# Modulated layer with recurrent and convolution branches and top-two routed experts

A Trainium2 kernel in raw Bass, and a series of changes to it. Each change is traced through the code, then its result is given.

The kernel normalises and modulates the token rows, projects them through `w_in` into recurrent and convolution branches, and projects the result back through `w_out`; a router then sends each token to two of 32 experts. SP streams weight pieces through a ring of three `piece` buffers, where `load_piece` waits on `piece_used` (or `ada1_used`) before it reuses a slot, and DVE's `release` raises `piece_used`. Weights and activations are split into a high and a low part by the scalar and vector engines, and PE adds three products of these parts into PSUM. For the experts DVE builds `tok_tab`, `id_tab` and `gate_tab` with one column per block of 128 slots; Pool gathers token rows into `x_e` and scatters `y_e` into `y_d`, first for 32 expert blocks and then for overflow blocks in pairs. Every hand-over between engines is a counted semaphore wait.

## The inputs

The reference program's inputs, by name, type and shape:

~~~text
x: float32 [1, 1024, 1024]
c: float32 [1, 1024]
ctx: float32 [1, 256, 1024]
c_ctx: float32 [1024]
ada_w: float32 [1, 1024, 6144]
ada_b: float32 [1, 6144]
norm1_g: float32 [1, 1024]
norm2_g: float32 [1, 1024]
w_in: float32 [1, 1024, 2560]
rnn_conv_w: float32 [1, 4, 512]
rnn_conv_b: float32 [1, 512]
rg_wa: float32 [1, 2, 8, 64, 64]
rg_ba: float32 [1, 2, 512]
rg_wx: float32 [1, 2, 8, 64, 64]
rg_bx: float32 [1, 2, 512]
rg_lambda: float32 [1, 2, 512]
sc_conv_w: float32 [1, 3, 512]
w_out: float32 [1, 1024, 1024]
router_group_w: float32 [1, 1024, 4]
router_group_b: float32 [1, 4]
router_exp_w: float32 [1, 1024, 32]
router_exp_b: float32 [1, 32]
exp_w_gate: float32 [1, 32, 1024, 512]
exp_w_up: float32 [1, 32, 1024, 512]
exp_w_down: float32 [1, 32, 512, 1024]
final_norm_g: float32 [1024]
~~~

## The kernel

This version passes the check below. Parts that the changes do not touch are left out, as marked.

~~~python
from contextlib import ExitStack
import numpy as np
import concourse.bass as bass
from concourse import mybir
F32 = mybir.dt.float32
F32R = mybir.dt.float32r
I32 = mybir.dt.int32
U32 = mybir.dt.uint32
ACT = mybir.ActivationFunctionType
ALU = mybir.AluOpType
AX = mybir.AxisListType.X
P = 128
D = 1024
KT = D // P
SEQ, CTX = 1024, 256
NT = SEQ // P
NTC = NT + CTX // P
GRID_W = 64
TAPS, CTAPS = 4, 3
CT = 512 // P
RG_C = 8.0
EPS = 1e-6
NG, EPG, NE = 4, 8, 32
FF = 512
FT = FF // P
TOPK = 2
NOVF = (TOPK * SEQ) // P
NB = NE + NOVF + 2
NONE = 4096
LAT = CTX + 3
XC = LAT + SEQ
XR = XC + TAPS - 1
PIECE = 256
RING = 3
RAW, SPLIT = 6, 4
CHUNK = 4096
UNIT = CHUNK // 2
ROWS = {}
# ... lines 39 to 43 left out
NROWS = _at
def order(text):
    steps = []
    for word in text.split():
        name = word.rstrip("0123456789.")
        steps.append((name, *(int(n) for n in word[len(name):].split("."))))
    return steps
ACT_ORDER = order("""
# ... lines 52 to 55 left out
DVE_ORDER = order("""
# ... lines 57 to 62 left out
    def __init__(self, eng, sem):
        self.eng, self.sem, self.n = eng, sem, 0
    def did(self, instruction):
        instruction.then_inc(self.sem, 1)
        self.n = self.n + 1
    def wait(self):
        if self.n:
            self.eng.wait_ge(self.sem, self.n)
class Block:
    def __init__(self, n, half, par):
        self.n, self.half, self.par = n, half, par
class Chunk:
    def __init__(self, n, slot, turn):
        self.n, self.slot, self.turn = n, slot, turn
def layer(nc, A, out):
    ctx = ExitStack()
    with ctx:
        def sem(name):
            return ctx.enter_context(nc.semaphore(name))
        top = {"at": (nc.sbuf_base + 63) // 64 * 64}
        def place(name, shape, dt, at):
            return nc.alloc_sbuf_tensor_at(name, shape, dt, offset=at)
        def const(name, shape, dt=F32):
            n = int(np.prod(shape[1:])) * 4
            t = place(name, shape, dt, top["at"])
            top["at"] += (n + 31) // 32 * 32
            return t
        K = 1024
# ... lines 91 to 94 left out
        prm = const("prm", [P, P])
        prmT = const("prmT", [P, NROWS])
        silu_c = const("silu_c", [P, 2 * KT])
        mod_a = const("mod_a", [P, 2, KT])
        mod_s = const("mod_s", [P, 2, KT])
        q8 = const("q8", [P, 2 * CT])
        nq8 = const("nq8", [P, 2 * CT])
        spt = const("spt", [P, 5, 2 * CT])
        ssq = const("ssq", [P, 16])
        std = const("std", [P, 16])
        rstd = const("rstd", [P, 16])
        w_route = const("w_route", [P, KT, NG + NE])
        b_route = const("b_route", [1, NG + NE])
        adab2 = const("adab2", [16, PIECE])
        eps = const("eps", [P, 1])
        marks = const("marks", [P, 4])
        ones_e = const("ones_e", [P, NE])
        tok_id = const("tok_id", [P, TOPK, NT])
        tok_tab = const("tok_tab", [P, NB + 1], I32)
        id_tab = const("id_tab", [P, NB + 1], I32)
        gate_tab = const("gate_tab", [P, NB])
        ovf_exp = const("ovf_exp", [P, NOVF], I32)
        n_ovf = const("n_ovf", [P, 1], I32)
        tok_now = [const(f"tok_now{i}", [P, 1], I32) for i in range(2)]
        id_now = [const(f"id_now{i}", [P, 1], I32) for i in range(2)]
        gate_now = [const(f"gate_now{i}", [P, 1]) for i in range(2)]
        aH = (top["at"] + 63) // 64 * 64
        aY = aH + 80 * K
        aT = aY + 64 * K
        aWR = aT + 16 * K
        aWS = aWR + 24 * K
        assert aWS + 16 * K <= nc.sbuf_usable_end, (aWS + 16 * K, nc.sbuf_usable_end)
        h_hi = place("h_hi", [P, KT, SEQ], F32R, aH)
        h_lo = place("h_lo", [P, KT, SEQ], F32R, aH + 32 * K)
        hc_hi = place("hc_hi", [P, KT, CTX], F32R, aH + 64 * K)
        hc_lo = place("hc_lo", [P, KT, CTX], F32R, aH + 72 * K)
        x_all = place("x_all", [P, NTC, D], F32, aY)
        h_tmp = place("h_tmp", [P, 2, 512], F32, aT)
        piece = [place(f"piece{i}", [P, KT, PIECE], F32, aWR + 8 * K * i) for i in range(RING)]
        ws_hi = [place(f"ws_hi{i}", [P, KT, P], F32R, aWS + 8 * K * i) for i in range(2)]
        ws_lo = [place(f"ws_lo{i}", [P, KT, P], F32R, aWS + 8 * K * i + 4 * K) for i in range(2)]
        y_hi = [place(f"y_hi{i}", [P, SEQ], F32R, aY + 4 * K * i + (16 * K if i >= 4 else 0)) for i in range(8)]
        y_lo = [place(f"y_lo{i}", [P, SEQ], F32R, aY + 16 * K + 4 * K * i + (16 * K if i >= 4 else 0)) for i in range(8)]
        aR = aY + 32 * K
        gate_w = place("gate_w", [P, CT, 4, P], F32, aR)
# ... lines 140 to 148 left out
        assert r_end <= aT + 12 * K
        gelu_g = [place("gelu_g0", [P, SEQ], F32, aY + 12 * K), place("gelu_g1", [P, SEQ], F32, aY + 28 * K)]
        conv_u = [place(f"conv_u{i}", [P, SEQ], F32, aT + 12 * K * (1 - i)) for i in range(2)]
        conv_y = [place(f"conv_y{i}", [P, SEQ], F32, aT + 4 * K + 4 * K * i) for i in range(2)]
        wo_hi = place("wo_hi", [P, KT, D], F32R, aH)
        wo_lo = place("wo_lo", [P, KT, D], F32R, aH + 32 * K)
        rows = place("rows", [P, 4, D], F32, aH + 64 * K)
        x_in = [place(f"x_in{i}", [P, D], F32, aWS + 8 * K * i) for i in range(2)]
        x1 = [place(f"x1_{i}", [P, D], F32, aWS + 8 * K * i + 4 * K) for i in range(2)]
        norm2 = place("norm2", [P, D], F32, aT + 4 * K)
        m_row = [place(f"m_row{i}", [P, D], F32, aT + 4 * K * i) for i in range(2)]
        mT = [place(f"mT{i}", [P, KT, P], F32, aT + 8 * K + 4 * K * i) for i in range(2)]
        slot_hot = place("slot_hot", [P, 16, P], F32, aWR + 16 * K)
        rt = {"at": aWS}
        def tmp(name, shape, dt=F32):
            t = place(name, shape, dt, rt["at"])
            rt["at"] += (int(np.prod(shape[1:])) * 4 + 31) // 32 * 32
            assert rt["at"] <= aWS + 16 * K
            return t
# ... lines 168 to 185 left out
        rank = tmp("rank", [P, TOPK, NT])
        rank_i = tmp("rank_i", [P, TOPK, NT], I32)
        bq_i = tmp("bq_i", [P, TOPK, NT], I32)
        s_i = tmp("s_i", [P, TOPK, NT], I32)
        bq = tmp("bq", [P, TOPK, NT])
        s_f = tmp("s_f", [P, TOPK, NT])
        ov_k = tmp("ov_k", [P, TOPK, NT])
        blk_k = tmp("blk_k", [P, TOPK, NT])
        cnt = tmp("cnt", [P, NE])
        cnt_i = tmp("cnt_i", [P, NE], I32)
        extra = tmp("extra", [P, NE])
        incl = tmp("incl", [P, NE])
        excl = tmp("excl", [P, NE])
        ov_f = tmp("ov_f", [P, NOVF])
        slots_f = tmp("slots_f", [P, 2, NB])
        slot_v = tmp("slot_v", [P, NB])
        blk_hot = place("blk_hot", [P, TOPK * NT, 2, NB], F32, aY)
        ovf_c = place("ovf_c", [P, NOVF, NE], F32, aY + 8 * K)
        raw_at = [aWR] + [aH + 16 * K * i for i in range(5)]
# ... lines 205 to 217 left out
        main = ctx.enter_context(nc.psum_tensor("main", [P, 2, 1024], F32))
        lat = ctx.enter_context(nc.psum_tensor("lat", [P, 2, 512], F32))
        b6 = ctx.enter_context(nc.psum_tensor("b6", [P, 512], F32))
        b7 = ctx.enter_context(nc.psum_tensor("b7", [P, 512], F32))
        x1_d = nc.dram_tensor("x1_d", [SEQ, D], F32, kind="Internal").ap()
        m_d = nc.dram_tensor("m_d", [SEQ, D], F32, kind="Internal").ap()
        y_d = nc.dram_tensor("y_d", [TOPK * SEQ, D], F32, kind="Internal").ap()
        g2_d = nc.dram_tensor("g2_d", [1, D], F32, kind="Internal").ap()
# ... lines 226 to 236 left out
        S = {n: sem(n) for n in names}
# ... lines 238 to 262 left out
        N_MAIN = len(what)
        what_index = {w: n for n, w in enumerate(what)}
        def piece_src(kind, i):
            if kind == "ada1":
                return ada[:, :, PIECE * i:PIECE * (i + 1)]
            if kind == "ada2":
                return ada[:, :, 2 * D + PIECE * i:2 * D + PIECE * (i + 1)]
            if kind == "w":
                return w_in[:, :, w_col[i]:w_col[i] + PIECE]
            return w_out[:, 2 * i:2 * i + 2, :]
        def piece_dst(n):
            kind, _ = kinds[n]
            t = piece[n % RING]
            return t[:] if kind != "wo" else t[:].rearrange("p j n -> p (j n)").rearrange("p (j n) -> p j n", j=2)
        def piece_wait(eng, n):
            eng.wait_ge(ring_in[n % RING], 16 * (n // RING + 1))
        def col(name, i):
            at, n = ROWS[name]
            assert i < n
            return prmT[:, at + i:at + i + 1]
        def cols(name):
            at, n = ROWS[name]
            return prmT[:, at:at + n]
# ... lines 286 to 288 left out
        def bank(u):
            return main[:, (u % 4) // 2, 512 * (u % 2):512 * (u % 2) + 512]
# ... lines 291 to 293 left out
        def step_plan(i, k):
            b = Block(2 * i + 3 + k, i + (3 + k) // 2, (3 + k) % 2)
            cs = [Chunk(6 * i + 8 + 3 * k + c, (8 + 3 * k + c) % RAW, i + (8 + 3 * k + c) // RAW) for c in range(3)]
            return b, cs
        def plain(b):
            c0 = 3 * b - 1 if b else 0
            return Block(b, b // 2, b % 2), [Chunk(c0 + c, (c0 + c) % RAW, (c0 + c) // RAW) for c in range(3)]
        def before(b):
            return Block(b.n - 1, b.half - 1 + b.par, 1 - b.par)
        def after(b):
            return Block(b.n + 1, b.half + b.par, 1 - b.par)
        LOOPS = (NE - 4) // 2
        LAST = Chunk(3 * NE - 1, (3 * NE - 1) % RAW, (3 * NE - 1) // RAW)
        def pair_plan(i):
            base = 3 * NE
            return [(Block(NE + 2 * i + k, NE // 2 + i, k),
                     [Chunk(base + 6 * i + 3 * k + c, (3 * k + c) % RAW, base // RAW + i) for c in range(3)])
                    for k in range(2)]
# ... lines 312 to 314 left out
        def _(sp):
            def rows_in(name, src):
                at, n = ROWS[name]
                sp.dma_start(prm[at:at + n, :], src).then_inc(S["params_in"], 16)
# ... lines 319 to 330 left out
            def load_piece(n):
                if n >= RING:
                    m = n - RING
                    if m < N_ADA1:
                        sp.wait_ge(S["ada1_used"], m + 1)
                    else:
                        sp.wait_ge(S["piece_used"], m - N_ADA1 + 1)
                sp.dma_start(piece_dst(n), piece_src(*kinds[n])).then_inc(ring_in[n % RING], 16)
            sp.dma_start(x_all[:, 0:4, :], x_rows[:, 0:4, :]).then_inc(S["x0_in"], 16)
# ... lines 340 to 360 left out
            sp.wait_ge(S["ylo_set"], KT)
            sp.dma_start(norm2[:], A["norm2_g"].to_broadcast([P, D])).then_inc(S["norm2_in"], 16)
            x_in_s, x1_out, m_out = [S["x_in0"], S["x_in1"]], [S["x1_out0"], S["x1_out1"]], [S["m_out0"], S["m_out1"]]
            sp.wait_ge(S["main_done"], N_MAIN)
            for t in range(2):
                sp.dma_start(x_in[t][:], A["x"][0, P * t:P * t + P, :]).then_inc(x_in_s[t], 16)
            sp.wait_ge(S["piece_used"], len(kinds) - N_ADA1)
            def load_chunk(c, which, e, guard):
                if guard:
                    sp.wait_ge(S["lo_done"], 2 * (c.n - RAW) + 2)
                src = exp_w[which]
                src = src[e] if isinstance(e, int) else src[bass.ds(e, 1)].rearrange("a p f -> (a p) f")
                sp.dma_start(raw[c.slot][:], src).then_inc(raw_in[c.slot], 16)
            sp.dma_start(raw[0][:], exp_w["g"][0]).then_inc(raw_in[0], 16)
            sp.wait_ge(S["row_set"], N_ADA2)
            sp.dma_start(g2_d, rows[0:1, 3, :]).then_inc(S["g2_out"], 16)
            sp.wait_ge(S["g2_out"], 16)
            for t in range(NT):
# ... lines 379 to 403 left out
            with sp.Fori(0, NOVF // 2) as i:
                with sp.If(2 * i < more):
                    for k, (b, cs) in enumerate(pair_plan(i)):
                        e = sp.value_load(ovf_exp[0:1, bass.ds(2 * i + k, 1)], min_val=0, max_val=NE - 1)
                        for c, which in zip(cs, "gud"):
                            load_chunk(c, which, e, True)
# ... lines 410 to 417 left out
            def fin_load(t):
                sp.dma_start(fin[t % 4][:, 0:2, :], y_rows[t]).then_inc(fx[t % 4], 16)
                sp.dma_start(fin[t % 4][:, 2, :], x1_d[P * t:P * t + P, :]).then_inc(fx[t % 4], 16)
# ... lines 421 to 430 left out
        def _(pool):
            own = Own(pool, S["pool_own"])
            own.did(pool.memset(ident[:], 0.0))
            own.did(pool.memset(ones[:], 1.0))
# ... lines 435 to 438 left out
            own.did(pool.affine_select(out=tri[:], in_=tri[:], compare_op=ALU.is_gt, fill=0.0, base=0,
                                       pattern=[[1, P]], channel_multiplier=-1))
            own.did(pool.iota(iota[:], [[1, P]], base=0, channel_multiplier=0, allow_small_or_imprecise_dtypes=True))
            own.did(pool.iota(tok_id[:].rearrange("p k t -> p (k t)"), [[P, TOPK * NT]], base=1, channel_multiplier=1,
                              allow_small_or_imprecise_dtypes=True))
            own.wait()
            pool.memset(ones_e[:], 1.0).then_inc(S["consts_set"], 1)
            pool.wait_ge(S["turned"], len(units))
            pool.memset(gate_w[:], 0.0).then_inc(S["gatew_zero"], 1)
            pool.wait_ge(S["unit_lo"], len(units))
            pool.memset(xr_pad[:], 0.0).then_inc(S["pads_set"], 1)
            for t in (r_a, t_s, v_s, i_h[0], i_h[1]):
                pool.memset(t[:, CTX:LAT], 0.0).then_inc(S["pads_set"], 1)
            def gather(b, first):
                if not first:
                    pool.wait_ge(S["tx_done"], b.n - 1)
                if not (isinstance(b.n, int) and b.n < 2):
                    pool.wait_ge(gath[b.par], 16 * b.half)
                pool.tensor_copy(tok_now[b.par][:], tok_tab[:, bass.ds(b.n + 1, 1)]).then_inc(S["ex_tok"], 1)
                pool.wait_ge(S["tabs_set"], 1)
                pool.wait_ge(S["ex_tok"], b.n + 1)
                pool.indirect_dma_start(out=x_e[b.par][:], out_offset=None, in_=m_d,
                                        in_offset=bass.IndirectOffsetOnAxis(ap=tok_now[b.par][:].bitcast(U32), axis=0),
                                        bounds_check=SEQ - 1, oob_is_err=False).then_inc(gath[b.par], 16)
            def gate_col(b, first):
                if not first:
                    pool.wait_ge(S["y_out"], b.n - 1)
                pool.tensor_copy(gate_now[b.par][:], gate_tab[:, bass.ds(b.n, 1)]).then_inc(S["ex_gate"], 1)
            def scatter(b, first):
                if not first:
                    pool.wait_ge(scat[b.par], 16 * b.half)
                pool.tensor_copy(id_now[b.par][:], id_tab[:, bass.ds(b.n + 1, 1)]).then_inc(S["ex_id"], 1)
                pool.wait_ge(S["tabs_set"], 1)
                pool.wait_ge(S["ex_id"], b.n + 1)
                pool.wait_ge(S["y_out"], b.n + 1)
                pool.indirect_dma_start(out=y_d, out_offset=bass.IndirectOffsetOnAxis(ap=id_now[b.par][:].bitcast(U32), axis=0),
                                        in_=y_e[b.par][:], in_offset=None,
                                        bounds_check=TOPK * SEQ - 1, oob_is_err=False).then_inc(scat[b.par], 16)
            def blk(n):
                return Block(n, n // 2, n % 2)
            pool.wait_ge(S["tabs_set"], 1)
            pool.wait_ge(S["m_out0"], 16 * (NT // 2))
            pool.wait_ge(S["m_out1"], 16 * (NT // 2))
            pool.memset(x_e[0][:], 0.0).then_inc(S["pool_own"], 1)
            pool.memset(x_e[1][:], 0.0).then_inc(S["pool_own"], 1)
            own.n = own.n + 2
            own.wait()
            gather(blk(0), True)
            gather(blk(1), True)
            gate_col(blk(0), True)
            gather(blk(2), False)
# ... lines 490 to 493 left out
            gather(blk(5), False)
            scatter(blk(0), True)
            gate_col(blk(3), False)
            scatter(blk(1), True)
            with pool.Fori(0, LOOPS) as i:
                for k in range(2):
                    gather(Block(2 * i + 6 + k, i + 3, k), False)
                    scatter(Block(2 * i + 2 + k, i + 1, k), False)
                    gate_col(Block(2 * i + 4 + k, i + 2, k), False)
            for b in (NE - 2, NE - 1):
                scatter(blk(b), False)
            more = pool.value_load(n_ovf[0:1, 0:1], min_val=0, max_val=NOVF)
            with pool.Fori(0, NOVF // 2) as i:
                with pool.If(2 * i < more):
                    for b, _ in pair_plan(i):
                        gate_col(b, False)
                        gather(Block(b.n + 2, b.half + 1, b.par), False)
                        scatter(b, False)
                    pool.wait_ge(S["tabs_set"], 1)
                    pool.wait_ge(scat[0], 16 * (NE // 2 + 1 + i))
                    pool.wait_ge(scat[1], 16 * (NE // 2 + 1 + i))
                    pool.memset(marks[:, 0:1], 0.0)
                pool.nop()
            pool.wait_ge(scat[0], 16 * (NE // 2))
            pool.wait_ge(scat[1], 16 * (NE // 2))
            pool.wait_ge(gath[0], 16 * (NE // 2 + 1))
            pool.wait_ge(gath[1], 16 * (NE // 2 + 1))
            pool.memset(marks[:, 0:1], 0.0).then_inc(S["moe_done_p"], 1)
        @block.tensor
        def _(pe):
            def three(out_ap, a, b, first, last):
                pe.matmul(out_ap, a[0], b[0], start=first, stop=False)
                pe.matmul(out_ap, a[0], b[1], start=False, stop=False)
                return pe.matmul(out_ap, a[1], b[0], start=False, stop=last)
            pe.wait_ge(S["consts_set"], 1)
            pe.wait_ge(S["params_in"], 160)
            pe.transpose(b7[:, 0:NROWS], prm[0:NROWS, :], ident[0:NROWS, 0:NROWS]).then_inc(S["params_turned"], 1)
            pe.wait_ge(S["silu_set"], 1)
            for n in range(N_ADA1):
                piece_wait(pe, n)
                for h in range(PIECE // P):
# ... lines 535 to 548 left out
            def main_tile(n, slot, turn, with_ctx):
                pe.wait_ge(S["m_lo"], n + 1)
                if turn is not None:
                    pe.wait_ge(free[slot], turn)
                w = (ws_hi[slot], ws_lo[slot])
                for j in range(KT):
                    for h in range(2):
                        mm = three(main[:, slot, 512 * h:512 * h + 512], (w[0][:, j, :], w[1][:, j, :]),
                                   (h_hi[:, j, 512 * h:512 * h + 512], h_lo[:, j, 512 * h:512 * h + 512]),
                                   j == 0, j == KT - 1)
                if with_ctx is not None:
                    if with_ctx:
                        pe.wait_ge(S["ctx_free"], with_ctx)
# ... lines 562 to 585 left out
            for n in range(10):
                is_xr = what[n][0] == "xr"
                main_tile(n, n % 2, n // 2 if n >= 2 else None, xr_seen if is_xr else None)
                xr_seen += is_xr
                if n in after_tile:
                    gates_of(*after_tile[n])
            gates_of(3, 1)
            def row_cast(a):
                pe.wait_ge(S["acc_set"], a + 1)
                if a >= 2:
                    pe.wait_ge(S["row_set"], a - 1)
                if a == 0:
                    pe.wait_ge(S["adab2_in"], 16)
                    pe.wait_ge(S["ctx_free"], CT)
                w, at = divmod(a * PIECE, D)
                o = (b7, b6)[a % 2][:, 0:PIECE]
                pe.matmul(o, ones[:], rows[:, w, at:at + PIECE], start=True, stop=False)
                pe.matmul(o, ident[0:16, a:a + 1].to_broadcast([16, P]), adab2[:], start=False, stop=True)\
                    .then_inc(S["bc_done"], 1)
            for n in range(10, N_MAIN):
                main_tile(n, n % 2, n // 2, None)
                for k in range(2):
                    if n >= 12:
                        row_cast(2 * (n - 12) + k)
            def turn_m(t):
                pe.wait_ge(S["m_set"], t + 1)
                if t:
                    pe.wait_ge(S["mT_set"], t)
                for j in range(KT):
                    mm = pe.transpose(lat[:, j // 4, P * (j % 4):P * (j % 4) + P], m_row[t % 2][:, P * j:P * j + P], ident[:])
                mm.then_inc(S["mturn_done"], 1)
# ... lines 617 to 654 left out
            def turn_x(b, first):
                pe.wait_ge(gath[b.par], 16 * b.half + 16)
                if not first:
                    pe.wait_ge(S["xl_set"], b.n)
                for j in range(KT):
                    mm = pe.transpose(main[:, 0, P * j:P * j + P], x_e[b.par][:, j:D:KT], ident[:])
                mm.then_inc(S["tx_done"], 1)
            def product(c, stationary, outs, kt):
# ... lines 663 to 673 left out
            def gate_up(which, b, c, first):
                if which == "g":
                    pe.wait_ge(S["xl_set"], b.n + 1)
                if not first:
                    pe.wait_ge(S["silu_e" if which == "g" else "h_set"], b.n)
                product(c, (xT_hi, xT_lo), [lat[:, 0 if which == "g" else 1, :]], KT)
            def turn_h(b, first):
                pe.wait_ge(S["h_set"], b.n + 1)
                if not first:
                    pe.wait_ge(S["hl_set"], b.n)
                for j in range(FT):
                    mm = pe.transpose(b6[:, P * j:P * j + P], h_act[:, j:FF:FT], ident[:])
                mm.then_inc(S["th_done"], 1)
            def down(b, c, first):
                pe.wait_ge(S["hl_set"], b.n + 1)
                if not first:
                    pe.wait_ge(S["y_out"], b.n)
                product(c, (hT_hi, hT_lo), [main[:, 1, 0:512], main[:, 1, 512:1024]], FT)
            def step(b, cs, turn_next=True):
                gate_up("g", b, cs[0], False)
                turn_h(before(b), isinstance(b.n, int) and b.n == 1)
                gate_up("u", b, cs[1], False)
                if turn_next:
                    turn_x(after(b), False)
                down(before(b), cs[2], isinstance(b.n, int) and b.n == 1)
# ... lines 699 to 723 left out
        def _(act):
# ... lines 725 to 731 left out
            def squares(g):
                t0, nt, _ = groups[g]
                act.wait_ge(S[("x0_in", "x1_in", "xc_in")[g]], 16)
                for t in range(t0, t0 + nt):
                    own.wait()
                    own.did(act.activation(lat[:].rearrange("p a n -> p (a n)"), x_all[:, t, :], ACT.Square,
                                           accum_out=ssq[:, t:t + 1]))
                own.wait()
                act.activation(std[:, t0:t0 + nt], ssq[:, t0:t0 + nt], ACT.Sqrt, scale=1.0 / D, bias=eps[:])\
                    .then_inc(S["std_set"], 1)
            def unit(u):
                g, j = units[u]
                t0, nt, is_ctx = groups[g]
                n = P * nt
                dst = hc_hi[:, j, :] if is_ctx else h_hi[:, j, P * t0:P * t0 + n]
                act.wait_ge(S["unit_h"], u + 1)
                act.activation(dst, h_tmp[:, u % 2, 0:n], ACT.Copy).then_inc(S["unit_hi"], 1)
            def split(n):
                pn = piece_no[("w", n // 2)]
                piece_wait(act, pn)
                if n >= 2:
                    act.wait_ge(S["main_done"], n - 1)
                src = piece[pn % RING][:, :, P * (n % 2):P * (n % 2) + P]
                act.activation(ws_hi[n % 2][:], src, ACT.Copy).then_inc(S["m_hi"], 1)
            act.wait_ge(S["coef_set"], 1)
            squares(0)
            for u in range(8):
                unit(u)
            split(0)
            squares(1)
            for u in range(8, 16):
                unit(u)
            squares(2)
            for u in range(16, 24):
                unit(u)
            split(1)
            count = {"g": 0, "y": 0}
# ... lines 769 to 790 left out
            def root(c, d):
                act.wait_ge(S["s2_set"], 2 * c + d + 1)
                act.activation(v_s[:], v_s[:], ACT.Sqrt).then_inc(S["s_set"], 1)
            def post(n):
# ... lines 795 to 797 left out
                if kind == "xr":
# ... lines 799 to 801 left out
                    act.activation(xr_pad[:, 2:2 + CTX], b6[:, 0:CTX], ACT.Copy).then_inc(S["ctx_free"], 1)
                    act.activation(xr_pad[:, LAT + 2:LAT + 2 + SEQ], src, ACT.Copy).then_inc(free[n % 2], 1)
                elif kind == "gr":
                    if c >= 2:
# ... lines 806 to 813 left out
            def y_high(tile):
                act.wait_ge(S["y_set"], tile + 1)
                src = i_h[0][:, LAT:XC] if tile < CT else conv_y[tile % 2][:]
                if tile >= CT:
                    act.wait_ge(S["ylo_set"], CT)
                act.activation(y_hi[tile][:], src, ACT.Copy).then_inc(S["yhi_set"], 1)
# ... lines 820 to 829 left out
            def mT_copy(t):
                act.wait_ge(S["mturn_done"], t + 1)
                if t >= 2:
                    act.wait_ge(S["logit_done"], t - 1)
                act.activation(mT[t % 2][:].rearrange("p j n -> p (j n)"), lat[:].rearrange("p a n -> p (a n)"), ACT.Copy)\
                    .then_inc(S["mT_set"], 1)
# ... lines 836 to 851 left out
            def hi(c, hf):
                k = (2 * c.slot + hf) % SPLIT
                act.wait_ge(raw_in[c.slot], 16 * c.turn + 16)
                if not (isinstance(c.n, int) and c.n < SPLIT // 2):
                    act.wait_ge(S["unit_used"], 2 * c.n + hf + 1 - SPLIT)
                act.activation(w_hi[k][:], raw[c.slot][:, UNIT * hf:UNIT * hf + UNIT], ACT.Copy).then_inc(S["hi_done"], 1)
            def x_high(b, first):
                act.wait_ge(S["tx_done"], b.n + 1)
                if not first:
                    act.wait_ge(S["unit_used"], up_units(b))
                act.activation(xT_hi[:].rearrange("p j n -> p (j n)"), main[:, 0, :], ACT.Copy).then_inc(S["xh_set"], 1)
            def silu(b, c_gate, first):
                act.wait_ge(S["unit_used"], 2 * c_gate.n + 2)
                if not first:
                    act.wait_ge(S["h_set"], b.n)
                act.activation(s_act[:], lat[:, 0, :], ACT.Silu).then_inc(S["silu_e"], 1)
            def h_high(b, c_prev_down):
                act.wait_ge(S["th_done"], b.n + 1)
                if c_prev_down is not None:
                    act.wait_ge(S["unit_used"], 2 * c_prev_down + 2)
                act.activation(hT_hi[:].rearrange("p j n -> p (j n)"), b6[:], ACT.Copy).then_inc(S["hh_set"], 1)
            def y_out(b, c_down):
                act.wait_ge(S["unit_used"], 2 * c_down + 2)
                act.wait_ge(S["ex_gate"], b.n + 1)
                if not (isinstance(b.n, int) and b.n < 2):
                    act.wait_ge(scat[b.par], 16 * b.half)
                act.activation(y_e[b.par][:], main[:, 1, :], ACT.Copy, scale=gate_now[b.par][:]).then_inc(S["y_out"], 1)
            def up_units(b):
                return 2 * (3 * (b.n - 1)) + 2 if not (isinstance(b.n, int) and b.n == 1) else 4
# ... lines 881 to 935 left out
        def _(dve):
            own = Own(dve, S["dve_own"])
            def tt(o, a, b, op):
                own.did(dve.tensor_tensor(o, a, b, op))
            def ts(o, a, s1, s2, op0, op1=None):
                own.did(dve.tensor_scalar(o, a, s1, s2, op0, op1) if op1 is not None else dve.tensor_scalar(o, a, s1, None, op0))
            own.did(dve.memset(eps[:], EPS))
# ... lines 943 to 949 left out
            dve.wait_ge(S["lam_exp"], 1)
            dve.tensor_scalar(spt[:, 2, :], spt[:, 1, :], 1.0, None, ALU.add).then_inc(S["lam_w"], 1)
            dve.wait_ge(S["lam_w"], 2)
            ts(spt[:, 0, :], spt[:, 2, :], -1.0, None, ALU.add)
# ... lines 954 to 968 left out
            ts(q8[:], spt[:, 3, :], RG_C, None, ALU.mult)
            dve.tensor_scalar(nq8[:], spt[:, 3, :], -RG_C, None, ALU.mult).then_inc(S["coef_set"], 1)
            def scale_rows(g):
                t0, nt, _ = groups[g]
                dve.wait_ge(S["std_set"], g + 1)
                own.did(dve.reciprocal(rstd[:, t0:t0 + nt], std[:, t0:t0 + nt]))
                own.wait()
                for t in range(t0, t0 + nt):
                    dve.tensor_scalar(x_all[:, t, :], x_all[:, t, :], rstd[:, t:t + 1], None, ALU.mult).then_inc(S["xs_set"], 1)
            scale_rows(0)
            dve.wait_ge(S["ada1_used"], N_ADA1)
            mod = b6[:, 0:4 * KT].rearrange("p (w j s) -> p w s j", w=2, s=2)
            ab = cols("ada_b").rearrange("p (w j) -> p w j", w=2)
# ... lines 982 to 1004 left out
            def unit_run(a, b):
                for u in range(a, b):
                    unit_h(u)
                    if u > a:
                        unit_l(u - 1)
                unit_l(b - 1)
            used = {"n": 0}
            def split(n):
                pn = piece_no[("w", n // 2)]
                dve.wait_ge(S["m_hi"], n + 1)
                src = piece[pn % RING][:, :, P * (n % 2):P * (n % 2) + P]
                dve.tensor_tensor(ws_lo[n % 2][:], src, ws_hi[n % 2][:], ALU.subtract).then_inc(S["m_lo"], 1)
                if n % 2:
                    release(pn)
            def release(pn):
                assert pn == N_ADA1 + used["n"], (pn, used)
                used["n"] += 1
                last = kinds[pn]
                if last[0] == "w":
                    dve.wait_ge(S["m_lo"], 2 * last[1] + 2)
                else:
                    own.wait()
                dve.memset(marks[:, 1:2], 0.0).then_inc(S["piece_used"], 1)
                dve.wait_ge(S["piece_used"], used["n"])
            unit_run(0, 8)
# ... lines 1030 to 1082 left out
            def y_low(tile):
                dve.wait_ge(S["yhi_set"], tile + 1)
                src = i_h[0][:, LAT:XC] if tile < CT else conv_y[tile % 2][:]
                dve.tensor_tensor(y_lo[tile][:], src, y_hi[tile][:], ALU.subtract).then_inc(S["ylo_set"], 1)
                dve.wait_ge(S["ylo_set"], tile + 1)
            def conv_v(n):
# ... lines 1089 to 1094 left out
                dve.wait_ge(free[n % 2], n // 2 + 1)
                dve.tensor_scalar(y[:], u[:], col("sc_w", CT + c), None, ALU.mult).then_inc(S["u_set"], 1)
                dve.wait_ge(S["u_set"], 3 * c + 1)
                if c < CT // 2:
                    ug, yg = (t[:].rearrange("p (r w) -> p r w", w=GRID_W) for t in (u, y))
                    sh = [(yg[:, :, 1:GRID_W], ug[:, :, 0:GRID_W - 1]), (yg[:, :, 0:GRID_W - 1], ug[:, :, 1:GRID_W])]
                else:
                    sh = [(y[:, GRID_W:SEQ], u[:, 0:SEQ - GRID_W]), (y[:, 0:SEQ - GRID_W], u[:, GRID_W:SEQ])]
                for k, (o, i) in enumerate(sh):
                    dve.scalar_tensor_tensor(out=o, in0=i, scalar=col("sc_w", 2 * k * CT + c), in1=o, op0=ALU.mult, op1=ALU.add)\
                        .then_inc(S["u_set"], 1)
                    dve.wait_ge(S["u_set"], 3 * c + 2 + k)
            def conv_b(n):
                _, c = what[n]
                dve.wait_ge(S["main_done"], n + 1)
                y = conv_y[c % 2]
                dve.tensor_tensor(y[:], main[:, n % 2, :], y[:], ALU.mult).then_inc(free[n % 2], 1)
                dve.wait_ge(free[n % 2], n // 2 + 1)
                dve.memset(marks[:, 2:3], 0.0).then_inc(S["y_set"], 1)
                dve.wait_ge(S["y_set"], CT + c + 1)
            def ada2(a):
# ... lines 1116 to 1119 left out
                w, at = divmod(a * PIECE, D)
                o = rows[:, w, at:at + PIECE]
                for j in range(KT):
                    src = piece[pn % RING][:, j, :]
                    if j == 0:
                        ins = dve.tensor_scalar(o, src, silu_c[:, j:j + 1], None, ALU.mult)
                    else:
                        ins = dve.scalar_tensor_tensor(out=o, in0=src, scalar=silu_c[:, j:j + 1], in1=o, op0=ALU.mult, op1=ALU.add)
                    if j < KT - 1:
                        own.did(ins)
                        own.wait()
                    else:
                        ins.then_inc(S["acc_set"], 1)
                dve.wait_ge(S["acc_set"], a + 1)
                release(pn)
            def row_out(a):
                dve.wait_ge(S["bc_done"], a + 1)
                w, at = divmod(a * PIECE, D)
                dve.tensor_copy(rows[:, w, at:at + PIECE], (b7, b6)[a % 2][:, 0:PIECE]).then_inc(S["row_set"], 1)
            run = {"split": split, "conv": conv, "scan": scan, "yrnn": y_rnn, "ylo": y_low, "v": conv_v, "b": conv_b,
                   "ada": ada2, "row": row_out}
            for name, *at in DVE_ORDER:
                run[name](*at)
            for i in range(4):
                pn = piece_no[("wo", i)]
                dve.wait_ge(S["wo_hi_s"], i + 1)
                own.did(dve.tensor_tensor(wo_lo[:, 2 * i:2 * i + 2, :].rearrange("p j n -> p (j n)"),
                                          piece[pn % RING][:].rearrange("p j n -> p (j n)"),
                                          wo_hi[:, 2 * i:2 * i + 2, :].rearrange("p j n -> p (j n)"), ALU.subtract))
                own.wait()
                dve.memset(marks[:, 3:4], 0.0).then_inc(S["wo_lo_s"], 1)
                dve.wait_ge(S["wo_lo_s"], i + 1)
                release(pn)
            dve.wait_ge(S["norm2_in"], 16)
            dve.wait_ge(S["row_set"], N_ADA2)
            own.did(dve.scalar_tensor_tensor(out=rows[:, 2, :], in0=rows[:, 2, :], scalar=1.0, in1=norm2[:], op0=ALU.add, op1=ALU.mult))
            own.wait()
            for t in range(NT):
                par = t % 2
                dve.wait_ge(S["main_done"], N_MAIN + t + 1)
                dve.wait_ge((S["x_in0"], S["x_in1"])[par], 16 * (t // 2) + 16)
                dve.wait_ge(S["row_set"], N_ADA2)
                if t >= 2:
                    dve.wait_ge((S["x1_out0"], S["x1_out1"])[par], 16 * (t // 2))
                dve.tensor_tensor(x1[par][:], main[:, par, :], rows[:, 0, :], ALU.mult).then_inc(free[par], 1)
                dve.wait_ge(free[par], (N_MAIN + t) // 2 + 1)
                dve.tensor_tensor(x1[par][:], x1[par][:], x_in[par][:], ALU.add).then_inc(S["x1_set"], 1)
                dve.wait_ge(S["std_set"], 3 + t + 1)
                own.did(dve.reciprocal(rstd[:, t:t + 1], std[:, t:t + 1]))
                own.wait()
                own.did(dve.scalar_tensor_tensor(out=m_row[par][:], in0=x1[par][:], scalar=rstd[:, t:t + 1], in1=rows[:, 2, :],
                                                 op0=ALU.mult, op1=ALU.mult))
                own.wait()
                dve.tensor_tensor(m_row[par][:], m_row[par][:], rows[:, 1, :], ALU.add).then_inc(S["m_set"], 1)
            def bc(ap, shape):
                return ap.to_broadcast(shape)
# ... lines 1176 to 1257 left out
            own.wait()
            ts(cnt_i[:], cnt_i[:], 7, None, ALU.logical_shift_right)
            ts(bq_i[:], rank_i[:], 7, None, ALU.logical_shift_right)
            ts(s_i[:], rank_i[:], P - 1, None, ALU.bitwise_and)
            own.wait()
            own.did(dve.tensor_copy(extra[:], cnt_i[:]))
# ... lines 1264 to 1273 left out
            own.wait()
            ts(ov_f[:], ov_f[:], float(NE - 1), None, ALU.min)
            own.wait()
            own.did(dve.tensor_copy(ovf_exp[:], ov_f[:]))
# ... lines 1278 to 1285 left out
            tt(ov_k[:], ov_k[:], e_k[:], ALU.subtract)
            ts(blk_k[:], bq[:], 1.0, None, ALU.min)
            own.wait()
            own.did(dve.scalar_tensor_tensor(out=ov_k[:], in0=ov_k[:], scalar=float(NE - 1), in1=blk_k[:], op0=ALU.add, op1=ALU.mult))
# ... lines 1290 to 1292 left out
            for k in range(TOPK):
                bh = blk_hot[:, NT * k:NT * k + NT, :, :]
                tt(bh[:, :, 0, :], iota[:, 0:NB].unsqueeze(1).to_broadcast([P, NT, NB]),
                   blk_k[:, k, :].unsqueeze(2).to_broadcast([P, NT, NB]), ALU.is_equal)
                for t in range(NT):
                    ts(slot_hot[:, NT * k + t, :], iota[:], s_f[:, k, t:t + 1], None, ALU.is_equal)
            own.wait()
            for k in range(TOPK):
                bh = blk_hot[:, NT * k:NT * k + NT, :, :]
                tt(bh[:, :, 1, :], bh[:, :, 0, :], gates[:, k, :].unsqueeze(2).to_broadcast([P, NT, NB]), ALU.mult)
            own.wait()
            for k in range(TOPK):
                bh = blk_hot[:, NT * k:NT * k + NT, :, :]
                ins = dve.tensor_tensor(bh[:, :, 0, :], bh[:, :, 0, :], tok_id[:, k, :].unsqueeze(2).to_broadcast([P, NT, NB]), ALU.mult)
                if k < TOPK - 1:
                    own.did(ins)
                    own.wait()
                else:
                    ins.then_inc(S["tabs_in"], 1)
            dve.wait_ge(S["tabs_done"], 1)
            own.did(dve.tensor_copy(slots_f[:].rearrange("p a b -> p (a b)"), b7[:, 0:2 * NB]))
            own.wait()
            own.did(dve.tensor_copy(gate_tab[:], slots_f[:, 1, :]))
            ts(slot_v[:], slots_f[:, 0, :], 0.0, float(NONE + 1), ALU.is_equal, ALU.mult)
            own.wait()
            own.did(dve.scalar_tensor_tensor(out=slot_v[:], in0=slots_f[:, 0, :], scalar=-1.0, in1=slot_v[:], op0=ALU.add, op1=ALU.add))
            own.wait()
            own.did(dve.tensor_copy(id_tab[:, 1:], slot_v[:]))
            own.wait()
            dve.tensor_scalar(tok_tab[:, 1:], id_tab[:, 1:], NONE + SEQ - 1, None, ALU.bitwise_and).then_inc(S["tabs_set"], 1)
            def lo(c, hf):
                k = (2 * c.slot + hf) % SPLIT
                dve.wait_ge(S["hi_done"], 2 * c.n + hf + 1)
                dve.tensor_tensor(w_lo[k][:], raw[c.slot][:, UNIT * hf:UNIT * hf + UNIT], w_hi[k][:], ALU.subtract)\
                    .then_inc(S["lo_done"], 1)
            def x_low(b):
                dve.wait_ge(S["xh_set"], b.n + 1)
                dve.tensor_tensor(xT_lo[:].rearrange("p j n -> p (j n)"), main[:, 0, :], xT_hi[:].rearrange("p j n -> p (j n)"),
                                  ALU.subtract).then_inc(S["xl_set"], 1)
            def h_mul(b, c_up, first):
                dve.wait_ge(S["silu_e"], b.n + 1)
                dve.wait_ge(S["unit_used"], 2 * c_up.n + 2)
                if not first:
                    dve.wait_ge(S["th_done"], b.n)
                dve.tensor_tensor(h_act[:], lat[:, 1, :], s_act[:], ALU.mult).then_inc(S["h_set"], 1)
            def h_low(b):
                dve.wait_ge(S["hh_set"], b.n + 1)
                dve.tensor_tensor(hT_lo[:].rearrange("p j n -> p (j n)"), b6[:], hT_hi[:].rearrange("p j n -> p (j n)"),
                                  ALU.subtract).then_inc(S["hl_set"], 1)
# ... lines 1342 to 1399 left out
_INS = ["x", "c", "ctx", "c_ctx", "ada_w", "ada_b", "norm1_g", "norm2_g", "w_in", "rnn_conv_w", "rnn_conv_b", "rg_wa",
        "rg_ba", "rg_wx", "rg_bx", "rg_lambda", "sc_conv_w", "w_out", "router_group_w", "router_group_b", "router_exp_w",
        "router_exp_b", "exp_w_gate", "exp_w_up", "exp_w_down", "final_norm_g"]
def kernel(**inputs):
# ... lines 1404 to 1407 left out
    for name in _INS:
        a = np.ascontiguousarray(inputs[name])
        arrays[f"in_{name}"] = a
        aps[name] = nc.dram_tensor(f"in_{name}", a.shape, mybir.dt.from_np(a.dtype), kind="ExternalInput").ap()
    out = nc.dram_tensor("out_0", (1, SEQ, D), F32, kind="ExternalOutput").ap()
# ... lines 1413 to 1416 left out
~~~

## The check

Each version is built for the chip and then run in the instruction-level simulator with its race detector on. The run must end, and the outputs must be finite and agree with the reference within bounds. A version can fail by a data race (a PSUM bank conflict among them), a semaphore race, a deadlock, NaN or inf, wrong values, a read of memory that it has not written, or a refusal by the build. The simulator fills memory that was never written with NaN and refuses most reads of bytes that still belong to an earlier tile.

## Change 1, to the kernel above

~~~diff
--- before.py
+++ after.py
@@ -110,8 +110,8 @@
         marks = const("marks", [P, 4])
         ones_e = const("ones_e", [P, NE])
         tok_id = const("tok_id", [P, TOPK, NT])
-        tok_tab = const("tok_tab", [P, NB + 1], I32)
-        id_tab = const("id_tab", [P, NB + 1], I32)
+        tok_tab = const("tok_tab", [P, NB], I32)
+        id_tab = const("id_tab", [P, NB], I32)
         gate_tab = const("gate_tab", [P, NB])
         ovf_exp = const("ovf_exp", [P, NOVF], I32)
         n_ovf = const("n_ovf", [P, 1], I32)
@@ -454,8 +454,7 @@
                     pool.wait_ge(S["tx_done"], b.n - 1)
                 if not (isinstance(b.n, int) and b.n < 2):
                     pool.wait_ge(gath[b.par], 16 * b.half)
-                pool.tensor_copy(tok_now[b.par][:], tok_tab[:, bass.ds(b.n + 1, 1)]).then_inc(S["ex_tok"], 1)
-                pool.wait_ge(S["tabs_set"], 1)
+                pool.tensor_copy(tok_now[b.par][:], tok_tab[:, bass.ds(b.n, 1)]).then_inc(S["ex_tok"], 1)
                 pool.wait_ge(S["ex_tok"], b.n + 1)
                 pool.indirect_dma_start(out=x_e[b.par][:], out_offset=None, in_=m_d,
                                         in_offset=bass.IndirectOffsetOnAxis(ap=tok_now[b.par][:].bitcast(U32), axis=0),
@@ -467,8 +466,7 @@
             def scatter(b, first):
                 if not first:
                     pool.wait_ge(scat[b.par], 16 * b.half)
-                pool.tensor_copy(id_now[b.par][:], id_tab[:, bass.ds(b.n + 1, 1)]).then_inc(S["ex_id"], 1)
-                pool.wait_ge(S["tabs_set"], 1)
+                pool.tensor_copy(id_now[b.par][:], id_tab[:, bass.ds(b.n, 1)]).then_inc(S["ex_id"], 1)
                 pool.wait_ge(S["ex_id"], b.n + 1)
                 pool.wait_ge(S["y_out"], b.n + 1)
                 pool.indirect_dma_start(out=y_d, out_offset=bass.IndirectOffsetOnAxis(ap=id_now[b.par][:].bitcast(U32), axis=0),
@@ -509,10 +507,10 @@
                         gate_col(b, False)
                         gather(Block(b.n + 2, b.half + 1, b.par), False)
                         scatter(b, False)
-                    pool.wait_ge(S["tabs_set"], 1)
                     pool.wait_ge(scat[0], 16 * (NE // 2 + 1 + i))
+                    pool.tensor_copy(id_now[0][:], id_tab[:, 0:1]).then_inc(S["pool_own"], 1)
                     pool.wait_ge(scat[1], 16 * (NE // 2 + 1 + i))
-                    pool.memset(marks[:, 0:1], 0.0)
+                    pool.tensor_copy(id_now[1][:], id_tab[:, 0:1]).then_inc(S["pool_own"], 1)
                 pool.nop()
             pool.wait_ge(scat[0], 16 * (NE // 2))
             pool.wait_ge(scat[1], 16 * (NE // 2))
@@ -1140,6 +1138,10 @@
                    "ada": ada2, "row": row_out}
             for name, *at in DVE_ORDER:
                 run[name](*at)
+            dve.wait_ge(S["norm2_in"], 16)
+            dve.wait_ge(S["row_set"], N_ADA2)
+            own.did(dve.scalar_tensor_tensor(out=rows[:, 2, :], in0=rows[:, 2, :], scalar=1.0, in1=norm2[:], op0=ALU.add, op1=ALU.mult))
+            own.wait()
             for i in range(4):
                 pn = piece_no[("wo", i)]
                 dve.wait_ge(S["wo_hi_s"], i + 1)
@@ -1150,10 +1152,6 @@
                 dve.memset(marks[:, 3:4], 0.0).then_inc(S["wo_lo_s"], 1)
                 dve.wait_ge(S["wo_lo_s"], i + 1)
                 release(pn)
-            dve.wait_ge(S["norm2_in"], 16)
-            dve.wait_ge(S["row_set"], N_ADA2)
-            own.did(dve.scalar_tensor_tensor(out=rows[:, 2, :], in0=rows[:, 2, :], scalar=1.0, in1=norm2[:], op0=ALU.add, op1=ALU.mult))
-            own.wait()
             for t in range(NT):
                 par = t % 2
                 dve.wait_ge(S["main_done"], N_MAIN + t + 1)
@@ -1317,9 +1315,9 @@
             own.wait()
             own.did(dve.scalar_tensor_tensor(out=slot_v[:], in0=slots_f[:, 0, :], scalar=-1.0, in1=slot_v[:], op0=ALU.add, op1=ALU.add))
             own.wait()
-            own.did(dve.tensor_copy(id_tab[:, 1:], slot_v[:]))
-            own.wait()
-            dve.tensor_scalar(tok_tab[:, 1:], id_tab[:, 1:], NONE + SEQ - 1, None, ALU.bitwise_and).then_inc(S["tabs_set"], 1)
+            own.did(dve.tensor_copy(id_tab[:], slot_v[:]))
+            own.wait()
+            dve.tensor_scalar(tok_tab[:], id_tab[:], NONE + SEQ - 1, None, ALU.bitwise_and).then_inc(S["tabs_set"], 1)
             def lo(c, hf):
                 k = (2 * c.slot + hf) % SPLIT
                 dve.wait_ge(S["hi_done"], 2 * c.n + hf + 1)
~~~

The change drops the spare column of `tok_tab` and `id_tab`, replaces the `marks` memset in the overflow loop with copies into `id_now`, and moves the `norm2` update ahead of the `wo` loop. Two things are to be checked: whether `id_now` is overwritten only after its scatter has finished, and whether `norm2_in` can reach 16 before any `wo` piece is released by that loop.

Each scatter adds 16 to `scat[b.par]`. The 32 expert blocks give each parity 16 scatters, and overflow trip `i` brings it to 17 + `i`. The copy into `id_now[0]` stands behind `scat[0]` at `16 * (NE // 2 + 1 + i)`, and the copy into `id_now[1]` behind the same count on `scat[1]`. Each copy comes after the scatter that reads its buffer has finished, so this place holds.

SP raises `norm2_in` with its `norm2` DMA. Between that line and `sp.wait_ge(S["piece_used"], len(kinds) - N_ADA1)` SP's only instructions are the `main_done` wait and two `x_in` loads, so the pieces this wait counts are loaded ahead of the `norm2` DMA. The assert in `release` makes the four `wo` pieces consecutive, and with `RING = 3` the load of the fourth waits for the release of the first.

That release is in the loop, which DVE now enters only after `dve.wait_ge(S["norm2_in"], 16)`. SP waits on `piece_used` for DVE, and DVE waits on `norm2_in` for SP. Neither moves again: a deadlock.

Verdict: it deadlocks.

Result: the version deadlocked.

~~~text
DeadlockException: Deadlock detected!
simulate(): machine quiescent with 48 timeline(s) still parked — deadlock:
  core 0 I-2400: parked on DeviceAcquire { device: Engine { engine: PE, component: WAIT_STAGE }, role: OTHER, parts: DeviceParts { mask: 65535, mode: 0 } }
  core 0 I-2400: parked on SemWait { wait: SyncWait { sync_type: semaphore, id: 158, ant_name: Some("wo_lo_s"), wait_mode: sem_ge_imm, wait_value: Some(1), wait_reg: None }, receive_overhead_ns: 29 }
  core 0 I-2401: parked on DeviceAcquire { device: Engine { engine: PE, component: WAIT_STAGE }, role: OTHER, parts: DeviceParts { mask: 65535, mode: 0 } }
  core 0 I-2402: parked on DeviceAcquire { device: Engine { engine: PE, component: WAIT_STAGE }, role: OTHER, parts: DeviceParts { mask: 65535, mode: 0 } }
[cut]
~~~

## Change 2, to the kernel above

~~~diff
--- before.py
+++ after.py
@@ -110,8 +110,8 @@
         marks = const("marks", [P, 4])
         ones_e = const("ones_e", [P, NE])
         tok_id = const("tok_id", [P, TOPK, NT])
-        tok_tab = const("tok_tab", [P, NB + 1], I32)
-        id_tab = const("id_tab", [P, NB + 1], I32)
+        tok_tab = const("tok_tab", [P, NB], I32)
+        id_tab = const("id_tab", [P, NB], I32)
         gate_tab = const("gate_tab", [P, NB])
         ovf_exp = const("ovf_exp", [P, NOVF], I32)
         n_ovf = const("n_ovf", [P, 1], I32)
@@ -454,8 +454,7 @@
                     pool.wait_ge(S["tx_done"], b.n - 1)
                 if not (isinstance(b.n, int) and b.n < 2):
                     pool.wait_ge(gath[b.par], 16 * b.half)
-                pool.tensor_copy(tok_now[b.par][:], tok_tab[:, bass.ds(b.n + 1, 1)]).then_inc(S["ex_tok"], 1)
-                pool.wait_ge(S["tabs_set"], 1)
+                pool.tensor_copy(tok_now[b.par][:], tok_tab[:, bass.ds(b.n, 1)]).then_inc(S["ex_tok"], 1)
                 pool.wait_ge(S["ex_tok"], b.n + 1)
                 pool.indirect_dma_start(out=x_e[b.par][:], out_offset=None, in_=m_d,
                                         in_offset=bass.IndirectOffsetOnAxis(ap=tok_now[b.par][:].bitcast(U32), axis=0),
@@ -467,8 +466,7 @@
             def scatter(b, first):
                 if not first:
                     pool.wait_ge(scat[b.par], 16 * b.half)
-                pool.tensor_copy(id_now[b.par][:], id_tab[:, bass.ds(b.n + 1, 1)]).then_inc(S["ex_id"], 1)
-                pool.wait_ge(S["tabs_set"], 1)
+                pool.tensor_copy(id_now[b.par][:], id_tab[:, bass.ds(b.n, 1)]).then_inc(S["ex_id"], 1)
                 pool.wait_ge(S["ex_id"], b.n + 1)
                 pool.wait_ge(S["y_out"], b.n + 1)
                 pool.indirect_dma_start(out=y_d, out_offset=bass.IndirectOffsetOnAxis(ap=id_now[b.par][:].bitcast(U32), axis=0),
@@ -1317,9 +1315,9 @@
             own.wait()
             own.did(dve.scalar_tensor_tensor(out=slot_v[:], in0=slots_f[:, 0, :], scalar=-1.0, in1=slot_v[:], op0=ALU.add, op1=ALU.add))
             own.wait()
-            own.did(dve.tensor_copy(id_tab[:, 1:], slot_v[:]))
-            own.wait()
-            dve.tensor_scalar(tok_tab[:, 1:], id_tab[:, 1:], NONE + SEQ - 1, None, ALU.bitwise_and).then_inc(S["tabs_set"], 1)
+            own.did(dve.tensor_copy(id_tab[:], slot_v[:]))
+            own.wait()
+            dve.tensor_scalar(tok_tab[:], id_tab[:], NONE + SEQ - 1, None, ALU.bitwise_and).then_inc(S["tabs_set"], 1)
             def lo(c, hf):
                 k = (2 * c.slot + hf) % SPLIT
                 dve.wait_ge(S["hi_done"], 2 * c.n + hf + 1)
~~~

The change removes the leading spare column of `tok_tab` and `id_tab`, indexes both by `b.n`, and drops the `tabs_set` waits inside `gather` and `scatter`. Two things are to be checked: whether the writes and reads of both tables agree on the column of every block up to the last prefetch, and whether every table read still follows the `tabs_set` increment.

`NB` is 32 + 16 + 2 = 50, and `slot_v` has 50 columns. `dve.tensor_copy(id_tab[:], slot_v[:])` now puts block n in column n, and `tok_tab[:]` is computed from `id_tab[:]` column by column. `gather` and `scatter` read `bass.ds(b.n, 1)`, the index `gate_col` uses on `gate_tab`. The last overflow pair has `i` = 7 and `k` = 1, hence block 32 + 14 + 1 = 47; its prefetch gathers block 49, the last column. Writes and reads agree, and all indices stay inside the tables.

DVE counts the `id_tab` copy with `own.did`, passes `own.wait()`, and then increments `tabs_set` on the `tok_tab` instruction itself, so a count of 1 means both tables are complete. Pool executes `pool.wait_ge(S["tabs_set"], 1)` ahead of `gather(blk(0), True)`, and the gathers and scatters follow in its program. Each removed wait stood after the table read of its own call, so it did not guard that read, and the wait ahead of the first gather covers all of them. The waits on `ex_tok` and `ex_id` for `b.n + 1` still hold each indirect DMA until its index copy has completed.

Verdict: it passes the check.

Result: the version passed the check.

## Change 3, on top of change 2

~~~diff
--- before.py
+++ after.py
@@ -507,10 +507,10 @@
                         gate_col(b, False)
                         gather(Block(b.n + 2, b.half + 1, b.par), False)
                         scatter(b, False)
-                    pool.wait_ge(S["tabs_set"], 1)
                     pool.wait_ge(scat[0], 16 * (NE // 2 + 1 + i))
+                    pool.tensor_copy(id_now[0][:], id_tab[:, 0:1]).then_inc(S["pool_own"], 1)
                     pool.wait_ge(scat[1], 16 * (NE // 2 + 1 + i))
-                    pool.memset(marks[:, 0:1], 0.0)
+                    pool.tensor_copy(id_now[1][:], id_tab[:, 0:1]).then_inc(S["pool_own"], 1)
                 pool.nop()
             pool.wait_ge(scat[0], 16 * (NE // 2))
             pool.wait_ge(scat[1], 16 * (NE // 2))
~~~

The change replaces the `tabs_set` wait and the `marks` memset at the end of the overflow branch with copies of `id_tab[:, 0:1]` into `id_now[0]` and `id_now[1]`, each incrementing `pool_own`. Two things are to be checked: whether each scatter has finished reading `id_now` before the copy overwrites it, and whether no later wait depends on `pool_own` increments that `own.n` does not count.

An overflow trip scatters one block of each parity, and each scatter adds 16 to its `scat`. The 32 expert blocks bring each parity to 16 · 16, and trip `i` brings it to 16 · (17 + `i`), exactly the count each copy stands behind. The Trainium skill's page "DMA: Bandwidth & Descriptors" states that the full increment means the data has landed, so the scatter is done with its indices. The next scatter writes `id_now` again from its own column, behind the `ex_tok` wait of the gather ahead of it, which covers the earlier copies into `id_now`, and its DMA waits on `ex_id`. The copied column 0 is written before `tabs_set`, which Pool awaited ahead of its first gather.

`Own.wait` asks for `self.n`, which these increments leave alone. Pool's wait after the two `x_e` memsets, with `own.n` raised by 2, stands ahead of the overflow loop. From that loop to the end of Pool's program no wait is on `pool_own`. A wait for a count already reached stays met, so the extra `pool_own` increments change no order.

Verdict: it passes the check.

Result: the version passed the check.

## Change 4, on top of change 3

~~~diff
--- before.py
+++ after.py
@@ -466,7 +466,8 @@
             def scatter(b, first):
                 if not first:
                     pool.wait_ge(scat[b.par], 16 * b.half)
-                pool.tensor_copy(id_now[b.par][:], id_tab[:, bass.ds(b.n, 1)]).then_inc(S["ex_id"], 1)
+                pool.tensor_copy(id_now[b.par][:], id_tab[:, bass.ds(b.n + 1, 1)]).then_inc(S["ex_id"], 1)
+                pool.wait_ge(S["tabs_set"], 1)
                 pool.wait_ge(S["ex_id"], b.n + 1)
                 pool.wait_ge(S["y_out"], b.n + 1)
                 pool.indirect_dma_start(out=y_d, out_offset=bass.IndirectOffsetOnAxis(ap=id_now[b.par][:].bitcast(U32), axis=0),
~~~

The change makes `scatter` copy column `b.n + 1` of `id_tab` instead of column `b.n`, and adds a wait on `tabs_set` after that copy. Two things are to be checked: whether the column copied into `id_now` holds the row ids of the block whose results are in `y_e`, and whether index `b.n + 1` stays within the `NB` columns of `id_tab` for every block.

In the version it starts from, `dve.tensor_copy(id_tab[:], slot_v[:])` puts block n's row ids in column n, and `tok_tab` is derived from it in the same columns. `gather` reads column `b.n` of `tok_tab`, and `gate_col` reads column `b.n` of `gate_tab`, so `y_e[b.par]` holds block `b.n`'s results. `scatter` now copies column `b.n + 1` into `id_now`: block 0's results go to block 1's rows, block 1's to block 2's, and so on.

The smallest column that a scatter copies is 1. Each of the `TOPK * SEQ` = 2048 token choices has its own id and one slot, so the rows listed in column 0 are the target of no scatter. `y_d` is an Internal DRAM tensor, so those rows keep the NaN fill, and `fin_load` brings them in through `y_rows[t]`. Other rows receive another block's results.

`NB` is 50 and the last scatter is block 47, so index 48 stays inside the table. The added `tabs_set` wait is already met. The shifted column alone leaves non-finite rows in `y_d`.

Verdict: it produces NaN or inf.

Result: the version produced NaN or inf.

~~~text
NonfiniteError: y_d has 10240 nan elements, 3.90625%
~~~
